# A change to a kernel

A Trainium2 kernel in raw Bass. Each change is traced through the code before it is run; then its result is given, and at the end why.

## The inputs

From the reference program:

~~~python
D_MODEL = 1024
BATCH = 1
SEQ = 512
DEPTH = 1
RET_HEADS = 4
RET_DK = 256
RET_DV = 512
RET_CHUNK = 128
RET_QK_W = RET_HEADS * RET_DK
RET_V_W = RET_HEADS * RET_DV
ATT_GROUPS = ((128, 1), (512, 4), (2048, 16))
N_ATT_GROUPS = len(ATT_GROUPS)
ATT_HEADS_PER_GROUP = 4
ATT_HEAD_DIM = 128
ATT_GROUP_W = ATT_HEADS_PER_GROUP * ATT_HEAD_DIM
N_ATT_HEADS = N_ATT_GROUPS * ATT_HEADS_PER_GROUP
REL_BUCKETS = 32
REL_MAX_DIST = 2048
D_FF = 4 * D_MODEL
N_BRANCHES = 2
RMS_EPS = 1e-6
GN_EPS = 1e-5
ROPE_BASE = 10000.0
IN_SIZES = ([RET_QK_W, RET_QK_W, RET_V_W, RET_V_W]
            + [ATT_GROUP_W] * (3 * N_ATT_GROUPS)
            + [D_MODEL] * N_BRANCHES)
IN_COLS = sum(IN_SIZES)
IN_OFFSETS = [sum(IN_SIZES[:i + 1]) for i in range(len(IN_SIZES) - 1)]
DEPTH_2 = 2
GRID_W = 64
CTX_LEN = 256
N_GROUPS = 4
GROUP_W = D_MODEL // N_GROUPS
HEAD_DIM = 64
N_HEADS = GROUP_W // HEAD_DIM
NA_WIN_ROWS = 8
NA_WIN_COLS = 16
SGU_CHUNK = 128
DIFF_QK_DIM = HEAD_DIM // 2
def setup_inputs(seed=0):
    out = dict(first_inputs(seed))
    for name, value in second_inputs(seed + 1).items():
        if name != "x":
            out[name + "_2"] = value
    return out
def setup_inputs(seed=0):
    import zlib
    import numpy as np
    out = dict(_drawn_inputs(seed))
    spreads = {}
    factors = {'norm1_g': 5.035,
     'ret_gn_g': 8.0,
     'ret_gn_b': 8.0,
     'norm2_g': 3.656,
     'norm1_g_2': 8.0,
     'norm2_g_2': 4.787,
     'na_rpb_2': 38.24,
     'sgu_ln_g_2': 8.0,
     'sgu_ln_b_2': 8.0,
     'sgu_b_2': 8.0,
     'diff_lq1_2': 8.0,
     'diff_lk1_2': 8.0,
     'diff_lq2_2': 8.0,
     'diff_lk2_2': 8.0,
     'diff_subln_g_2': 64.0,
     'final_g_2': 9.058}
    for name, (base, spread) in spreads.items():
        noise = np.random.default_rng([zlib.crc32(name.encode()), seed]).standard_normal(out[name].shape)
        drawn = base * np.exp(spread * noise) if base else spread * noise
        out[name] = __import__('jax').numpy.asarray(drawn.astype(out[name].dtype))
    for name, factor in factors.items():
        out[name] = (out[name] * factor).astype(out[name].dtype)
    return out
~~~

## The kernel

This version passes the check below. Parts that the changes do not touch are left out, as marked.

~~~python
from contextlib import ExitStack
import concourse.bass as bass
from concourse import mybir
F32 = mybir.dt.float32
F32R = mybir.dt.float32r
ALU = mybir.AluOpType
ACT = mybir.ActivationFunctionType
AX = mybir.AxisListType
P = 128
DM = 1024
KT = DM // P
S = 512
SC = 256
FF = 4 * DM
RET_HEADS, RET_DK, RET_DV = 4, 256, 512
# ... lines 16 to 24 left out
UCOLS = 1536
GW = 256
HD = 64
NA_ROWS, NA_COLS, GRID = 8, 16, 64
NB_DR, NB_W = 2 * NA_ROWS - 1, 128
NB_ROW = NB_DR * NB_W
DIFF_D = 32
# ... lines 32 to 82 left out
        self.head, self.tile, self.ctx, self.group, self.pos, self.size = head, tile, of_ctx, group, pos, size
        self.keys = SC if of_ctx else S + SC
def att_items(l):
    its = [Item(h, t, False, h, t, 4) for h in range(4) for t in range(4)]
# ... lines 87 to 89 left out
def build(nc, d, out):
# ... lines 91 to 97 left out
    ctx = ExitStack()
    with ctx:
        def at(name, shape, dtype, offset):
            return nc.alloc_sbuf_tensor_at(name, shape, dtype, offset=offset)
        def sem(name):
            return ctx.enter_context(nc.semaphore(name))
# ... lines 104 to 136 left out
        H0 = o
        hs_hi = at("hs_hi", [P, KT, S], F32R, H0)
        hs_lo = at("hs_lo", [P, KT, S], F32R, H0 + 16384)
        F1 = H0 + 32768
# ... lines 141 to 187 left out
        CX = at("CX", [P, KT, SC], F32, CXO)
# ... lines 189 to 197 left out
        Q2 = F2 + 24576
        naq, nak, dfq, dfk = (at(nm, [P, 2, S], F32, Q2 + 4096 * i) for i, nm in enumerate(("naq", "nak", "dfq", "dfk")))
        naqc, nakc, dfqc, dfkc = (at(nm, [P, 2, SC], F32, Q2 + 16384 + 2048 * i)
# ... lines 201 to 215 left out
        dfk_lo = at("dfk_lo", [P, 2, S], F32R, Q2 + 12288)
        dfkc_lo = at("dfkc_lo", [P, 2, SC], F32R, Q2 + 22528)
        dfkc_hi = at("dfkc_hi", [P, 2, SC], F32R, Q2 + 38560)
# ... lines 219 to 224 left out
        wst = at("wst", [P, 4, P], F32, H0 + 34816)
        ln_gb = at("ln_gb", [P, 2, GW], F32, H0 + 36864)
        cc = at("cc", [P, 2 * P], F32, H0 + 39424)
        rotm = at("rotm", [P, P], F32, H0 + 40448)
        rot_t = [at(f"rot_t{i}", [P, S], F32, H0 + 40960 + 2048 * i) for i in range(2)]
        dfk_hi = at("dfk_hi", [P, 2, S], F32R, H0 + 43008)
        sbb = [at("sbb0", [P, 768], F32, H0 + 25600), at("sbb1", [P, 768], F32, Q2 + 41120)]
        na_bias = at("na_bias", [P, 4, NB_DR - 1, GRID], F32, H0 + 28672)
        qz_hi = [at(f"qz_hi{i}", [P, 2, S], F32R, H0 + 4096 * i) for i in range(2)]
        qz_lo = [at(f"qz_lo{i}", [P, 2, S], F32R, H0 + 8192 + 4096 * i) for i in range(2)]
        nak_hi = at("nak_hi", [P, 2, S], F32R, Q2 + 8192)
        nakc_hi = at("nakc_hi", [P, 2, SC], F32R, Q2 + 20480)
        nak_lo = at("nak_lo", [P, 2, S], F32R, Q2 + 4096)
# ... lines 238 to 243 stand in the diff
        X01 = PS[:, 4:6, :].rearrange("p b n -> p (b n)")[:, 0:768]
        SPAIR = [PS[:, 2 * i:2 * i + 2, :].rearrange("p b n -> p (b n)")[:, 0:768] for i in range(2)]
        S3 = [PS[:, 3 * i:3 * i + 3, :].rearrange("p b n -> p (b n)") for i in range(2)]
        T2 = PS[:, 6:8, :].rearrange("p b n -> p (b n)")[:, 0:768]
        O2 = PS[:, 7, 256:512]
        CB = [C0, C1]
        const_in = sem("const_in")
        vrow_in = sem("vrow_in")
        x_in = sem("x_in")
        rel_in = sem("rel_in")
        w_in = [sem("w_in0"), sem("w_in1")]
        hi_done, lo_done = sem("w_hi_done"), sem("w_lo_done")
        gemm_done, psum_free = sem("gemm_done"), sem("psum_free")
        vec_t = sem("vec_transposed")
        csil_ready, mod_ready = sem("csil_ready"), sem("mod_ready")
        ada0_in = [sem(f"ada0_in{i}") for i in range(4)]
        ada0_sum, ada0_done = sem("ada0_sum"), sem("ada0_done")
        ada_in = [sem("ada_in0"), sem("ada_in1")]
        ada_sum, ada_mm, ada_evac = sem("ada_sum"), sem("ada_mm"), sem("ada_evac")
        av_out, av_in = [sem("av_out0"), sem("av_out1")], [sem("av_in0"), sem("av_in1")]
        xt_done, xt_read = sem("xt_done"), sem("xt_read")
        rel_ready, u_done, u_read, bias_g_in = (sem(s) for s in ("rel_ready", "u_done", "u_read", "bias_g_in"))
        bias_in = [sem(f"bias_in{r}") for r in range(4)]
        u_out = [sem("u_out0"), sem("u_out1")]
        sq_ready, sq_used, std_ready, rstd_ready, nf_ready, nhi_done, hs_ready = (
            sem(s) for s in ("sq_ready", "sq_used", "std_ready", "rstd_ready", "nf_ready", "nhi_done", "hs_ready"))
        x_ready, eps_ready = sem("x_ready"), sem("eps_ready")
        rope_in, decay_in = sem("rope_in"), sem("decay_in")
        roped, s_done, s_masked, pv_done, o_evac, v_centred, gsq_done, var_done, gstd_done, zf_done, zhi_done, zlo_done = (
            sem(s) for s in ("roped", "ret_s_done", "ret_s_masked", "ret_pv_done", "ret_o_evac", "v_centred",
                             "gsq_done", "var_done", "gn_std_done", "z_f32_done", "z_hi_done", "z_lo_done"))
        acc_free = sem("acc_free")
        merged_a = sem("merged_a")
        sc_done, mx_done, exp_done, p_ready, t_done, pt_ready, apv_done, att_hi_done, att_lo_done = (
            sem(s) for s in ("att_scores", "att_max", "att_exp", "att_p", "att_pt_psum", "att_pt",
                             "att_pv", "att_hi", "att_lo"))
        mf_done, mhi_done, mlo_done = sem("merge_f32"), sem("merge_hi"), sem("merge_lo")
        midf_done, midhi_done, midlo_done, y_free = sem("mid_f32"), sem("mid_hi_done"), sem("mid_lo_done"), sem("y_free")
        yt_done, yt_evac, out_done = sem("out_transposed"), sem("out_evac"), sem("out_done")
        v3_t, v2_t, v3_done = sem("vec3_transposed"), sem("vec2_transposed"), sem("vec3_done")
        vrow2_in, lam_in, lam_dot, lam_exp = (sem(n_) for n_ in ("vrow2_in", "lam_in", "lam_dot", "lam_exp"))
        rpb_zero, rpb_in, nb_out = sem("rpb_zero"), [sem("rpb_in0"), sem("rpb_in1")], [sem("nb_out0"), sem("nb_out1")]
        ctx_in, ct_done, ct_read = sem("ctx_in"), sem("ct_done"), sem("ct_read")
        cc_in, rope2_in, ws_in, dft_in, ln_in, bb_in = (
            sem(n_) for n_ in ("cc_in", "rope2_in", "ws_in", "dft_in", "ln_in", "bb_in"))
        f1_done, u_evac, rot_done, rot_read, ws_done, wst_ready, f2_done, f2_read = (
            sem(n_) for n_ in ("f1_done", "u_evac", "rot_done", "rot_read", "ws_done", "wst_ready", "f2_done", "f2_read"))
# ... lines 291 to 303 stand in the diff
        wout2 = d["w_out_2"].rearrange("l (k p) n -> l p k n", p=P)
        wf12 = d["w_ff1_2"].rearrange("l (k p) n -> l p k n", p=P)
        wf22 = d["w_ff2_2"].rearrange("l (k p) n -> l p k n", p=P)
        av_dram = nc.dram_tensor("av_scratch", [2, S, 256], F32, kind="Internal").ap()
        u_dram = nc.dram_tensor("u_scratch", [ATT_HEADS, P, UCOLS], F32, kind="Internal").ap()
# ... lines 309 to 315 left out
        block = ctx.enter_context(nc.Block())
        def feed(sp, load, w1, w2, n0, between=None):
# ... lines 318 to 335 left out
        def _(sp):
            def load(n, par, src, kt=KT):
                if not (isinstance(n, int) and n < 2):
                    sp.wait_ge(lo_done, n - 1)
                sp.dma_start(raw[par][:, 0:kt], src).then_inc(w_in[par], 16)
            def cols(w, c, k0=0, kt=KT):
                return w[:, k0:k0 + kt, bass.ds(c, 256)]
            for name, (r0, rows) in V1.items():
                sp.dma_start(vrow1[r0:r0 + rows], d[name].rearrange("a (r p) -> (a r) p", p=P)).then_inc(vrow_in, 16)
            for name, (r0, rows) in V3.items():
                src = d[name].rearrange("l g p -> (l g) p") if name == "sgu_b_2" else d[name].rearrange("a (r p) -> (a r) p", p=P)
# ... lines 347 to 357 left out
            for l in range(2):
                for name, (r0, rows) in V2.items():
                    src = d[name].rearrange("l (r p) -> l r p", p=P)[l]
# ... lines 361 to 382 left out
            with sp.Fori(1, RET_HEADS) as h:
                sp.wait_ge(s_masked, 4 * h)
                sp.dma_start(decay[:], d["decay"][bass.ds(h, 1)].rearrange("a p s -> (a p) s")).then_inc(decay_in, 16)
# ... lines 386 to 391 left out
            for p_ in range(2):
                n = FU["att0"] + 9 * p_
                for hh in range(2):
                    c = (2 * p_ + hh) * P
                    for g in range(GROUPS):
                        u = n + 6 * hh + g
                        sp.wait_ge(lo_done, u - 1)
                        for qk in range(2):
                            last = sp.dma_start(raw[u % 2][:, :, qk * P:(qk + 1) * P], wqk[:, :, g, qk, c:c + P])
                            last.then_inc(w_in[u % 2], 8 * 2)
                    if hh == 0:
                        for g in range(GROUPS):
                            load(n + 3 + g, (n + 3 + g) % 2, wqk[:, :, g, 2, 256 * p_:256 * p_ + 256])
            for j in range(4):
                load(FU["gate_b"] + j, (FU["gate_b"] + j) % 2, cols(win, GB0 + 256 * j))
            for j in range(4):
                load(FU["att_out"] + j, j % 2, cols(wao, 256 * j, 0, 4), 4)
            for j in range(4):
                load(FU["w_o"] + j, j % 2, cols(wo, 256 * j))
            def load_context():
                sp.wait_ge(gemm_done, R(FU["ff"]))
                sp.dma_start(c_tok[:], d["ctx_2"].rearrange("b (t p) n -> p (b t) n", p=P)).then_inc(ctx_in, 16)
            feed(sp, load, wf1, wf2, FU["ff"], load_context)
            for l in range(2):
# ... lines 416 to 423 stand in the diff
                sp.dma_start(rope2[:], d["rope2"]).then_inc(rope2_in, 16)
                sp.dma_start(ws[:], d["sgu_w_2"][l].rearrange("g p q -> p g q")).then_inc(ws_in, 16)
                for half in range(2):
                    sp.dma_start(dft[:, half], d["dft"][half].rearrange("(t p) n -> p t n", p=P)).then_inc(dft_in, 16)
                for half, name in enumerate(("sgu_ln_g_2", "sgu_ln_b_2")):
# ... lines 429 to 434 stand in the diff
                    for up in range(2):
# ... lines 436 to 442 stand in the diff
                sp.wait_ge(yt_evac, 2 * t + 2)
                sp.dma_start(out.rearrange("b (t p) n -> p (b t) n", p=P)[:, t], x_out[:, t]).then_inc(out_done, 16)
            sp.wait_ge(out_done, 64)
        @block.tensor
        def _(pe):
            def product(dst, lhi, llo, rhi, rlo, start, stop):
                pe.matmul(dst, lhi, rhi, start=start, stop=False)
                pe.matmul(dst, llo, rhi, start=False, stop=False)
                return pe.matmul(dst, lhi, rlo, start=False, stop=stop)
            def gemm(n, par, act_hi, act_lo, kt=KT, tokens=None, ready=None, cact=None, cready=None, sec=0):
# ... lines 453 to 464 left out
                for m in range(0 if by_row_tile else 2):
                    if not (isinstance(n, int) and n < 2):
                        pe.wait_ge(psum_free, R(n - 2, sec) + m + 1)
                    dst = G[2 * par + m]
# ... lines 469 to 472 left out
                    else:
                        for t in range(2):
                            tok = tokens(2 * m + t)
# ... lines 476 to 482 left out
                dst = CB[par]
# ... lines 484 to 519 left out
            for head in range(ATT_HEADS):
                for c in range(3):
# ... lines 522 to 525 left out
                    dst = G[2 + i % 2]
# ... lines 527 to 541 left out
            for a in range(12):
                if a % 4 == 0:
                    pe.wait_ge(ada0_sum, a // 4 + 1)
                w_ = ada0[a // 4][:, 0, (a % 4) * P:(a % 4 + 1) * P]
# ... lines 546 to 563 left out
            def ret_head(h, n, with_out, first=False):
# ... lines 565 to 589 left out
                for e in range(4):
                    if e == 3:
                        pe.wait_ge(o_evac, 4 * h + 1)
                    dst = (X0, X1, C0, X0)[e]
# ... lines 594 to 713 left out
            def attention(l, kind, sems, score, values):
                done_t, pt_ok, p_ok, pv, outs = sems
                its, i0, g0 = att_items(l)
# ... lines 717 to 737 left out
            for l in range(2):
                wc = l == 0
# ... lines 740 to 757 left out
                for t in range(T):
                    if t >= 4:
                        pe.wait_ge(u_evac, 6 * l + t - 3)
                    src, tt = (fo, t) if t < 4 else (foc, t - 4)
# ... lines 762 to 765 left out
                for j in range(4):
                    src = (dfq, dfk)[j // 2]
                    pe.matmul((X0, X1, C0, C1)[j][:], rotm[:], src[:, j % 2, :], start=True, stop=True).then_inc(rot_done, 1)
# ... lines 769 to 774 left out
                for c in range(2):
                    pe.wait_ge(rot_read, 4 * l + c + 1)
# ... lines 777 to 780 left out
                    mm.then_inc(f2_done, 1)
                if wc:
                    pe.wait_ge(rot_read, 3)
                    for c in range(2):
                        for t in range(2):
                            for half in range(2):
                                mm = pe.matmul(C0[:, 256 * c:256 * c + 256], u_f[:, 4 + t, c, half * P:(half + 1) * P],
                                               dft[:, half, t, 0:S:2], start=t + half == 0, stop=t == 1 and half == 1)
                    mm.then_inc(f2_done, 1)
                pe.wait_ge(wst_ready, l + 1)
                pe.wait_ge(vn_ready, l + 1)
                for t in range(T):
                    for g in range(4):
                        c_ = (t % 2) * GW + g * HD
                        mm = pe.matmul(G[1 + t // 2][:, c_:c_ + HD], wst[:, g, :], sgu[:, t, GW + g * HD:GW + (g + 1) * HD],
                                       start=True, stop=True)
# ... lines 797 to 823 stand in the diff
                pe.wait_ge(df_pt, i0 + len(its))
                pe.wait_ge(df_out, att_items(l)[2] + its[-1].group + 1)
                def na_score(i, it):
                    c = it.head // 2
                    tok = slice(it.tile * P, (it.tile + 1) * P)
                    dst = S3[i % 2]
                    if it.pos == 0:
                        pe.wait_ge(nqz_ready, g0 + it.group + 1)
                    if i >= 2:
                        pe.wait_ge(na_exp, i0 + i - 1)
                    q_hi, q_lo = (z[it.head % 2][:, c, tok] for z in (qz_hi, qz_lo))
                    if not it.ctx:
                        product(dst[:, 0:S], q_hi, q_lo, nak_hi[:, c, :], nak_lo[:, c, :], True, True)
                    a_ = 0 if it.ctx else S
                    product(dst[:, a_:a_ + SC], q_hi, q_lo, nakc_hi[:, c, :], nakc_lo[:, c, :], True, True).then_inc(na_s, 1)
                pe.wait_ge(nk_split, 2 * l + 2)
                attention(l, "na", (na_t, na_pt, na_exp, na_pv, na_out), na_score, nav)
                pe.wait_ge(na_out, att_items(l)[2] + its[-1].group + 1)
                j = 0
                y0 = 16 * l
                for st in range(2 if wc else 1):
                    for c in range(2, 8):
# ... lines 846 to 850 left out
                        for t in range(2 if st else 4):
                            tt = t + 4 * st
                            if c < 4:
                                src = sgu[:, tt, GW + (c - 2) * P:GW + (c - 1) * P]
                            elif c < 6:
                                src = sgu[:, tt, (c - 4) * P:(c - 3) * P]
                            else:
                                src = y_diff[:, tt, (c - 6) * P:(c - 5) * P]
# ... lines 859 to 861 left out
                pe.wait_ge(y_lo, y0 + (16 if wc else 8))
# ... lines 863 to 886 left out
        def _(act):
            qk_units = [FU["att0"] + 9 * p_ + 6 * hh + g for p_ in range(2) for hh in range(2) for g in range(3)]
            def hi(n, kt=KT):
                extra = sum(1 for u in qk_units if u <= n and u % 2 == n % 2)
                act.wait_ge(w_in[n % 2], 16 * (n // 2 + 1 + extra))
                if n >= 2:
                    act.wait_ge(gemm_done, R(n - 1))
                act.copy(w_hi[n % 2][:, 0:kt], raw[n % 2][:, 0:kt]).then_inc(hi_done, 1)
# ... lines 895 to 1010 left out
            def bias_row(head, r_):
# ... lines 1012 to 1014 left out
                if r_ == 0:
                    for g in range(2):
                        src = bass.AP(u_dram.tensor, base + 1024 + 256 * g + 127, [[UCOLS - 1, P], [1, P]])
# ... lines 1018 to 1035 left out
            for p_ in range(2):
# ... lines 1037 to 1044 left out
                for j in range(9):
                    hi(n + j + 1)
                    for m in range(2):
                        b_ = evac(n + j, (n + j) % 2, m)
                        if 3 <= j < 6:
                            dst = av[:, 0] if j == 3 else av_raw[j - 4][:]
# ... lines 1051 to 1084 left out
            for j in range(4):
                u = FU["att_out"] + j
                hi(u + 1, 4 if j < 3 else KT)
                for m in range(2):
                    q = 2 * j + m
                    b_ = evac(u, u % 2, m)
# ... lines 1091 to 1096 left out
            for j in range(4):
                u = FU["w_o"] + j
                hi(u + 1)
                for m in range(2):
                    q = 2 * j + m
                    b_ = evac(u, u % 2, m)
# ... lines 1103 to 1125 left out
            def gated(c, n, par, j, gates, nr, sec=0):
                for r_ in range(nr):
# ... lines 1128 to 1132 left out
                    else:
                        for m in range(2):
                            q = 2 * j + m
                            last = act.activation(y_t[2][:, 256 * m:256 * m + 256], CB[par][:, 256 * m:256 * m + 256],
# ... lines 1137 to 1162 left out
            for k in range(KT):
                act.wait_ge(ct_done, k + 1)
                act.copy(CX[:, k, :], G[k % 2][:, 0:SC]).then_inc(ct_read, 1)
# ... lines 1166 to 1168 left out
            for l in range(2):
                wc = l == 0
                T = 6 if wc else 4
                n = FU[f"w_in_{l}"]
                if wc:
                    norm(X, (x_ready, lambda k: 8 + k + 1), unit=n + 1)
                    norm(CX, None, SC, C0)
                else:
                    norm(X, x_tiles(Y0["ff_0"] + 84, 3), unit=n + 1)
                    norm(CX, (y_free, lambda k: 3 + Y0["ff_0"] + 84 + 3 * (k // 2) + 3), SC, C0)
                norm_hi(mod2[l][:, 0, 0:8], hj)
                norm_hi(mod2[l][:, 1, 0:8], hj + 1, hc_hi, SC)
# ... lines 1181 to 1187 stand in the diff
                        act.wait_ge(gemm_done, R(n + u) + r_ + 1)
                        b_ = result_bank(par, r_)
                        if u in fm:
                            dst = fm[u][0][:, r_, :] if r_ < 2 else fm[u][1][:]
                            act.activation(dst, b_[:] if r_ < 2 else b_[:].rearrange("p (m s) -> p m s", m=2), ACT.Copy,
                                           scale={1: HD ** -0.5, 6: DIFF_D ** -0.5}.get(u, 1.0)).then_inc(psum_free, 1)
                        elif u in (4, 5):
                            act.activation(sgu[:, 2 * r_:2 * r_ + 2, GW * (u - 4):GW * (u - 3)],
                                           b_[:].rearrange("p (t n) -> p t n", t=2), ACT.Gelu_apprx_tanh).then_inc(psum_free, 1)
                        else:
                            act.copy((nav if u == 3 else dfv)[:, 2 * r_:2 * r_ + 2, :],
                                     b_[:].rearrange("p (t n) -> p t n", t=2)).then_inc(psum_free, 1)
                for t in range(T):
                    act.wait_ge(f1_done, 6 * l + t + 1)
                    act.copy(u_f[:, t], G[t % 4][:].rearrange("p (c n) -> p c n", c=2)).then_inc(u_evac, 1)
                act.wait_ge(ws_done, l + 1)
# ... lines 1204 to 1231 stand in the diff
                        act.wait_ge(pv, i0 + i)
                    nt = it.keys // P
                    act.copy(pt2[:, 0:nt, :], T2[:, 0:it.keys].rearrange("p (t n) -> p t n", t=nt)).then_inc(pt_ok, 1)
                def df_exps(i, it):
# ... lines 1236 to 1238 left out
                    if it.pos == 0 and it.group > 1:
                        act.wait_ge(df_out, g0 + it.group - 1)
                    for half, (dst, done) in enumerate(((sba[i % 2], df_e1), (sbb[i % 2], df_e2))):
                        act.activation(dst[:, 0:it.keys], S3[i % 2][:, 768 * half:768 * half + it.keys], ACT.Exp,
                                       bias=dneg[:, i % 2, half:half + 1],
                                       accum_out=dden[:, it.group % 2, half, it.pos:it.pos + 1]).then_inc(done, 1)
                df_exps(0, its[0])
# ... lines 1246 to 1259 stand in the diff
                    nqz_his(it)
                act.wait_ge(ss_ready, l + 1)
                act.activation(y_std[:, 0:T, :], y_ss[:, 0:T, :], ACT.Sqrt, bias=eps_t[:, 0:1],
                               scale=1.0 / HD).then_inc(ystd_ready, 1)
                def na_exps(i, it):
# ... lines 1265 to 1267 left out
                    if it.pos == 0 and it.group > 1:
                        act.wait_ge(na_out, g0 + it.group - 1)
                    act.activation(sba[i % 2][:, 0:it.keys], S3[i % 2][:, 0:it.keys], ACT.Exp, bias=stat2[:, i % 2:i % 2 + 1],
                                   accum_out=den[:, it.group % 2, it.pos:it.pos + 1]).then_inc(na_exp, 1)
                na_exps(0, its[0])
                for i in range(N_):
                    if i + 1 < N_:
                        na_exps(i + 1, its[i + 1])
# ... lines 1276 to 1281 stand in the diff
                    w_ = SC if st else S
                    for c in range(8):
                        if c < 2:
                            src = (y_foc if st else y_fo)[:, c, :]
                        else:
                            act.wait_ge(ytp_done, 12 * l + j + 1)
                            src = G[j % 4][:, 0:w_]
                            j += 1
                        act.copy((hc_hi if st else hs_hi)[:, c, :], src).then_inc(y_hi, 1)
# ... lines 1291 to 1306 left out
            for i in range(8):
                act.wait_ge(yt_done, i + 1)
                act.copy(x_out[:, i // 2, (i % 2) * 512:(i % 2) * 512 + 512], G[i % 2][:]).then_inc(yt_evac, 1)
        @block.vector
        def _(dve):
# ... lines 1312 to 1346 left out
            def lo(n, par, kt=KT):
                dve.wait_ge(hi_done, n + 1)
                dve.tensor_tensor(w_lo[par][:, 0:kt], raw[par][:, 0:kt], w_hi[par][:, 0:kt].bitcast(F32),
                                  ALU.subtract).then_inc(lo_done, 1)
            for a in range(3):
                w_ = ada0[a]
                dve.wait_ge(ada0_in[a], 16)
                dve.tensor_tensor(w_[:], w_[:], bass.AP(csil, 0, [csil[:].ap[0], [1, KT], [0, 512]]), ALU.mult)
                for k in (4, 2, 1):
                    dve.drain()
                    last = dve.tensor_tensor(w_[:, 0:k], w_[:, 0:k], w_[:, k:2 * k], ALU.add)
# ... lines 1358 to 1383 left out
            def ada_slot(s, i=None, two=True):
# ... lines 1385 to 1389 left out
                for kk in range(2):
# ... lines 1391 to 1393 left out
                    for v in range(2 if two else 1):
                        c_ = csil2[:, v, k:k + 1] if two else csil[:, k:k + 1]
                        if k == 0:
                            last = dve.tensor_scalar(acc[:, v, :], ada_raw[par][:, kk, :], c_, None, ALU.mult)
                        else:
                            last = dve.scalar_tensor_tensor(out=acc[:, v, :], in0=ada_raw[par][:, kk, :], scalar=c_,
# ... lines 1400 to 1405 left out
            def ada_take2(g, l):
                dve.wait_ge(ada_mm, g + 1)
                c0 = 4 * g - (80 if l else 32)
                for v in range(2):
                    last = dve.tensor_tensor(mod2[l][:, v, bass.ds(c0, 4)], (X1 if l else C1)[:, 4 * v:4 * v + 4],
# ... lines 1411 to 1422 left out
            def z_f32(h):
# ... lines 1424 to 1430 left out
                for e in range(4):
                    last = dve.scalar_tensor_tensor(out=ro[:, e, :], in0=ro[:, e, :], scalar=vec1[:, bass.ds(80 + 4 * h + e, 1)],
# ... lines 1433 to 1609 left out
            def residual(n, j, nr, sec=0):
                for r_ in range(nr):
# ... lines 1612 to 1615 left out
                    else:
                        c_ = CX[:, 2 * j:2 * j + 2, :]
                        dve.tensor_tensor(c_, c_, y_t[2][:].rearrange("p (m s) -> p m s", m=2), ALU.add).then_inc(y_free, 1)
            def feed_forward(n0, end, sec, nr, mf, suffix):
                def part(name, k, i=None):
# ... lines 1621 to 1665 left out
            for l in range(2):
                wc = l == 0
                T = 6 if wc else 4
                n = FU[f"w_in_{l}"]
                scales(l, 0, 8)
                lo(n + 1, (n + 1) % 2)
                norm_rstd()
                norm_apply(X, scale2[:, 0, 0, :], mod2[l][:, 0, 0:8], hj)
                norm_rstd(SC)
# ... lines 1675 to 1681 stand in the diff
                dve.wait_ge(psum_free, R(n + 6))
                for t in range(T):
                    dve.bn_stats(ln_st[:, t, :], sgu[:, t, GW:2 * GW])
                dve.drain()
                for t in range(T):
                    last = dve.bn_aggr(ln_mv[:, t, :], ln_st[:, t, :])
                last.then_inc(mv_ready, 1)
                if wc:
# ... lines 1690 to 1692 left out
                for j in range(4):
                    src = (dfq, dfk)[j // 2][:, j % 2, :]
                    dve.wait_ge(rot_done, 4 * l + j + 1)
                    if j >= 2:
                        dve.drain()
                    dve.tensor_tensor(rot_t[j % 2][:], (X0, X1, C0, C1)[j][:], rope2[:, 1, :], ALU.mult)
# ... lines 1699 to 1704 stand in the diff
                dve.tensor_scalar(subln[:], subln[:], 1.0 - LAM_INIT[l], None, ALU.mult)
                dve.drain()
                for t in range(T):
                    dve.tensor_scalar(sgu[:, t, GW:], sgu[:, t, GW:], ln_mv[:, t, 0:1], ln_rstd[:, t:t + 1],
                                      ALU.subtract, ALU.mult)
                dve.drain()
                v_ = sgu[:, 0:T, GW:]
# ... lines 1712 to 1722 stand in the diff
                        u_ = sgu[:, 2 * tt:2 * tt + 2, g * HD:(g + 1) * HD]
                        src = G[1 + tt][:].rearrange("p (t n) -> p t n", t=2)[:, :, g * HD:(g + 1) * HD]
# ... lines 1725 to 1747 stand in the diff
                    dve.tensor_reduce(dneg[:, i % 2, :], both, AX.X, ALU.max, negate=True).then_inc(df_mx, 1)
                def df_mix(i, it):
                    dve.wait_ge(df_e2, i0 + i + 1)
                    d1, d2 = (dden[:, it.group % 2, half, it.pos:it.pos + 1] for half in range(2))
# ... lines 1752 to 1760 left out
                def take(it, exps, sums, pv, dst, outs):
# ... lines 1762 to 1766 left out
                    dve.tensor_tensor(dst, O2[:, 0:it.size * HD].rearrange("p (t n) -> p t n", t=it.size),
                                      bass.AP(r_.tensor, r_.offset, [*r_.ap, [0, HD]]), ALU.mult).then_inc(outs, 1)
                def df_dst(it):
                    t0 = 4 if it.ctx else 0
# ... lines 1771 to 1773 left out
                def df_squares(it):
                    t0 = 4 if it.ctx else 0
                    dst = df_dst(it)
                    dve.drain()
                    dve.tensor_tensor(y_sq[:, 0:it.size, :], dst, dst, ALU.mult)
                    dve.drain()
                    return dve.tensor_reduce(y_ss[:, t0:t0 + it.size, it.head], y_sq[:, 0:it.size, :], AX.X, ALU.add)
                df_max(0, its[0])
                df_max(1, its[1])
                for i in range(N_):
                    df_mix(i, its[i])
                    ends = i and its[i - 1].pos == its[i - 1].size - 1
                    if ends:
# ... lines 1787 to 1796 stand in the diff
                def mask_bias(h):
                    dve.tensor_tensor(na_bias[:, h], na_bias[:, h], bc(na_mask[:], NB_DR - 1), ALU.add)
                    dve.drain()
                mask_bias(0)
                def na_max(i, it):
                    dve.wait_ge(na_s, i0 + i + 1)
                    if not it.ctx:
                        r0 = 6 - 2 * it.tile
                        dve.tensor_tensor(S3[i % 2][:, 0:S], S3[i % 2][:, 0:S],
                                          na_bias[:, it.head, r0:r0 + 8, :].rearrange("p r c -> p (r c)"), ALU.add)
                        dve.drain()
                    dve.tensor_reduce(stat2[:, i % 2:i % 2 + 1], S3[i % 2][:, 0:it.keys], AX.X, ALU.max,
                                      negate=True).then_inc(na_mx, 1)
                def na_take(it):
                    t0 = 4 if it.ctx else 0
                    take(it, na_exp, den[:, it.group % 2, :], na_pv,
                         sgu[:, t0:t0 + it.size, GW + it.head * HD:GW + (it.head + 1) * HD], na_out)
                def nqz_los(it):
                    dve.wait_ge(nqzhi_done, g0 + it.group + 1)
                    r_ = slice(HD * (it.head % 2), HD * (it.head % 2 + 1))
                    w_ = SC if it.ctx else S
                    dve.tensor_tensor(qz_lo[it.head % 2][r_, it.head // 2, 0:w_], (naqc if it.ctx else naq)[r_, it.head // 2, :],
                                      qz_hi[it.head % 2][r_, it.head // 2, 0:w_].bitcast(F32), ALU.subtract).then_inc(nqz_ready, 1)
                dve.wait_ge(nk_hi, 2 * l + 1)
                dve.tensor_tensor(nak_lo[:], nak[:], nak_hi[:].bitcast(F32), ALU.subtract).then_inc(nk_split, 1)
                nqz_los(first_of[0])
                dve.wait_ge(nk_hi, 2 * l + 2)
                dve.tensor_tensor(nakc_lo[:], nakc[:], nakc_hi[:].bitcast(F32), ALU.subtract).then_inc(nk_split, 1)
# ... lines 1825 to 1828 left out
                for i in range(N_):
                    if i == 0:
# ... lines 1831 to 1835 left out
                        dve.tensor_tensor(yv, yv, bass.AP(rv_.tensor, rv_.offset, [*rv_.ap, [0, HD]]), ALU.mult)
                        dve.drain()
                        dve.tensor_tensor(yv, yv, bc(subln[:], 4 * T), ALU.mult).then_inc(yd_ready, 1)
                    if i and its[i - 1].pos == its[i - 1].size - 1:
                        na_take(its[i - 1])
                    if i + 2 < N_:
                        if its[i + 2].pos == 0 and not its[i + 2].ctx:
                            mask_bias(its[i + 2].head)
                        dve.wait_ge(na_exp, i0 + i + 1)
# ... lines 1845 to 1850 stand in the diff
                for st in range(2 if wc else 1):
                    w_ = SC if st else S
                    for c in range(8):
                        k_ += 1
                        dve.wait_ge(y_hi, k_)
                        if c < 2:
                            src = (y_foc if st else y_fo)[:, c, :]
                        else:
                            src = G[j % 4][:, 0:w_]
                            j += 1
                        dve.tensor_tensor((hc_lo if st else hs_lo)[:, c, :], src, (hc_hi if st else hs_hi)[:, c, :].bitcast(F32),
                                          ALU.subtract).then_inc(y_lo, 1)
# ... lines 1863 to 1881 left out
        def _(pool):
            pool.wait_ge(rpb_zero, 2)
            def nb_load(i):
                if i >= 2:
                    pool.wait_ge(nb_out[i % 2], 16 * (i // 2))
                src = bass.AP(d["na_rpb_2"].tensor, i * NB_DR * (2 * NA_COLS - 1),
                              [[0, GRID], [2 * NA_COLS - 1, NB_DR], [1, 2 * NA_COLS - 1]])
                pool.dma_start(rpb[i % 2][:, :, GRID - NA_COLS:GRID + NA_COLS - 1], src).then_inc(rpb_in[i % 2], 16)
# ... lines 1890 to 1911 left out
def constants():
# ... lines 1913 to 1915 left out
    half = RET_DK // 2
# ... lines 1917 to 1947 left out
    inv = (np.float64(10000.0) ** (-np.arange(nf, dtype=np.float64) / nf)).astype(f)
    t = np.arange(S)
    by_axis = [(t // GRID).astype(f), (t % GRID).astype(f)]
    ang = np.stack([by_axis[(p % DIFF_D) // (2 * nf)] * inv[p % nf] for p in range(P)]).astype(np.float64)
    c["rope2"] = np.stack([np.cos(ang), np.sin(ang)], axis=1).astype(f)
    rot = np.zeros((P, P), f)
# ... lines 1954 to 1956 left out
        else:
            rot[m - nf, m] = 1
    c["rotm"] = rot
    col = np.arange(GRID)
    start = np.clip(col - NA_COLS // 2, 0, GRID - NA_COLS)
    inside = (col[None, :] >= start[:, None]) & (col[None, :] < start[:, None] + NA_COLS)
    c["na_mask"] = np.tile(np.where(inside, 0.0, NEG), (2, 1)).astype(f)
    return c
NAMES = ["x", "c", "w_ada", "b_ada", "norm1_g", "w_in", "rel_bias", "ret_gn_g", "ret_gn_b", "w_ret_out", "w_att_out",
         "w_o", "norm2_g", "w_ff1", "w_ff2", "norm_f_g", "c_2", "ctx_2", "c_ctx_2", "ada_w_2", "ada_b_2", "norm1_g_2",
         "norm2_g_2", "w_in_2", "w_out_2", "na_rpb_2", "sgu_ln_g_2", "sgu_ln_b_2", "sgu_w_2", "sgu_b_2", "diff_lq1_2",
         "diff_lk1_2", "diff_lq2_2", "diff_lk2_2", "diff_subln_g_2", "w_ff1_2", "w_ff2_2", "final_g_2"]
def kernel(**inputs):
    import numpy as np
# ... lines 1971 to 1973 left out
    arrays = {n: np.ascontiguousarray(inputs[n]) for n in NAMES}
# ... lines 1975 to 1982 left out
~~~

## The check

Each version is built for the chip and then run in the instruction-level simulator with its race detector on. The run must end, and the outputs must be finite and agree with the reference within bounds. A version can fail by a data race, a semaphore race, a deadlock, NaN or inf, wrong values, a read of memory that it has not written, or a refusal by the build. The simulator fills memory that was never written with NaN and refuses most reads of bytes that still belong to an earlier tile. The race detector takes semaphore waits and drains, with what follows from them, as order. Queue order serves between TensorE's matmuls and transposes, except in the row-tile case below; on another engine it does not order a compute instruction's write after an earlier compute instruction's read, whatever the distance. It also counts as data races, when nothing orders them, two engines on one PSUM bank and 32-partition quadrant, reads included; two matmuls from different row tiles of one tiling mode into one bank and quadrant; and two Pool instructions in which different Q7 cores both read or both write the same 16 partitions, the cores being counted from each operand's start partition. A wait on an engine's compute instruction covers its earlier compute instructions. Most reads of SBUF or PSUM bytes last written under another tensor's name are refused, padding included.

## Change 1, to the kernel above

~~~diff
--- before.py
+++ after.py
@@ -238,6 +238,13 @@
         nakc_lo = at("nakc_lo", [P, 2, SC], F32R, Q2 + 18432)
         sba = [at(f"sba{i}", [P, 768], F32, H0 + 16384 + 3072 * i) for i in range(2)]
         pt2 = at("pt2", [P, 6, P], F32, H0 + 22528)
+        dfq_hi = at("dfq_hi", [P, 2, S], F32R, F1 + 85152)
+        dfqc_hi = at("dfqc_hi", [P, 2, SC], F32R, F1 + 89248)
+        dfq_lo = at("dfq_lo", [P, 2, S], F32R, Q2 + 8192)
+        dfqc_lo = at("dfqc_lo", [P, 2, SC], F32R, Q2 + 20480)
+        qs = at("qs", [P, 8, S], F32R, 8320)
+        ks = at("ks", [P, 8, S + SC], F32R, 8320 + 16384)
+        qcs = at("qcs", [P, 8, SC], F32R, 8320 + 40960)
         PS = ctx.enter_context(nc.psum_tensor("psum", [P, 8, 512], F32))
         G = [PS[:, i, :] for i in range(4)]
         X0, X1, C0, C1 = (PS[:, i, :] for i in range(4, 8))
@@ -291,13 +298,14 @@
         mv_ready, lnstd_ready, vn_ready, sg_done, sg_out = (
             sem(n_) for n_ in ("ln_stats", "ln_std_ready", "v_normed", "sgu_mm", "sgu_out"))
         (df_s, df_split, df_mx, df_e1, df_e2, df_comb, df_t, df_pt, df_pv, df_out, ss_ready, ystd_ready, yd_ready, df_hi,
-         qzhi_done, qz_ready, nqz_ready, qz_zero, nqzhi_done, nk_hi, nk_split) = (
+         nqz_ready, qz_zero, nqzhi_done, nk_hi, nk_split) = (
             sem(n_) for n_ in ("df_s1", "df_split", "df_max", "df_e1", "df_e2", "df_comb", "df_t", "df_pt", "df_pv", "df_out",
-                               "df_squares", "df_std", "df_normed", "df_hi", "qz_hi_done", "qz_ready", "nqz_ready", "qz_zero",
+                               "df_squares", "df_std", "df_normed", "df_hi", "nqz_ready", "qz_zero",
                                "nqz_hi_done", "nk_hi", "nk_split"))
         na_s, na_mx, na_exp, na_t, na_pt, na_pv, na_out = (
             sem(n_) for n_ in ("na_s", "na_max", "na_exp", "na_t", "na_pt", "na_pv", "na_out"))
         ytp_done, y_hi, y_lo = sem("y_transposed"), sem("y_hi"), sem("y_lo")
+        stacked, stacked_c = [sem("stacked0"), sem("stacked1")], sem("stacked_ctx")
         nb_dram = nc.dram_tensor("nb_scratch", [2, 4, GRID, NB_ROW], F32, kind="Internal").ap()
         wada2 = d["ada_w_2"].rearrange("l (k p) n -> l p k n", p=P)
         win2 = d["w_in_2"].rearrange("l (k p) n -> l p k n", p=P)
@@ -416,8 +424,6 @@
                 n = FU[f"w_in_{l}"]
                 for j in range(9):
                     load(n + j, (n + j) % 2, cols(win2[l], 256 * j))
-                for j in range(2):
-                    load(n + 9 + j, (n + 9 + j) % 2, cols(wout2[l], 256 * j))
                 sp.wait_ge(gemm_done, R(n + 9))
                 sp.dma_start(cc[:], d["cc"]).then_inc(cc_in, 16)
                 sp.dma_start(rotm[:], d["rotm"]).then_inc(cc_in, 16)
@@ -429,6 +435,26 @@
                     sp.dma_start(ln_gb[:, half], bass.AP(d[name].tensor, l * GW, [[0, P], [1, GW]])).then_inc(ln_in, 16)
                 sp.dma_start(subln[:], bass.AP(d["diff_subln_g_2"].tensor, l * HD, [[0, P], [1, HD]])).then_inc(ln_in, 16)
                 sp.dma_start(na_mask[:], d["na_mask"]).then_inc(ln_in, 16)
+                def stack(dst, c0, w, src, quads, a, half, landed):
+                    r0, t0 = 64 * a + 32 * half, 2 * a + half
+                    for q in quads:
+                        sp.dma_start(dst[32 * q:32 * q + 32, t0:8:4, c0:c0 + w].bitcast(F32),
+                                     src[r0:r0 + 32].bitcast(F32)).then_inc(landed, 16)
+                sp.wait_ge(df_split, 4 * l + 3)
+                for a in range(2):
+                    for half in range(2):
+                        stack(ks, 0, S, dfk_hi, (0, 1), a, half, stacked[a])
+                        stack(ks, 0, S, dfk_lo, (2, 3), a, half, stacked[a])
+                        stack(qs, 0, S, dfq_hi, (0, 2), a, half, stacked[a])
+                        stack(qs, 0, S, dfq_lo, (1, 3), a, half, stacked[a])
+                        stack(ks, S, SC, dfkc_hi, (0, 1), a, half, stacked[a])
+                        stack(ks, S, SC, dfkc_lo, (2, 3), a, half, stacked[a])
+                if l == 0:
+                    sp.wait_ge(df_split, 4)
+                    for a in range(2):
+                        for half in range(2):
+                            stack(qcs, 0, SC, dfqc_hi, (0, 2), a, half, stacked_c)
+                            stack(qcs, 0, SC, dfqc_lo, (1, 3), a, half, stacked_c)
                 sp.wait_ge(sg_out, 3 if l == 0 else 5)
                 sp.wait_ge(rot_read, 4 * l + 4)
                 for h in range(4):
@@ -436,7 +462,8 @@
                         src = bass.AP(nb_dram.tensor, (l * 4 + h) * GRID * NB_ROW + (1 - up) * NB_W + GRID - 1,
                                       [[NB_ROW - 1, GRID], [NB_W, NB_DR - 1], [1, GRID]])
                         sp.dma_start(na_bias[up * GRID:(up + 1) * GRID, h], src).then_inc(bb_in, 16)
-                for j in range(2, 4):
+                sp.wait_ge(df_s, 24 if l == 0 else 40)
+                for j in range(4):
                     load(n + 9 + j, (n + 9 + j) % 2, cols(wout2[l], 256 * j))
                 feed(sp, load, wf12[l], wf22[l], n + 13)
             for t in range(4):
@@ -797,27 +824,23 @@
                     if t % 2:
                         mm.then_inc(sg_done, 1)
                 pe.wait_ge(sg_out, 3 * l + T // 2)
-                pe.wait_ge(df_split, 2 * l + 2)
                 pe.wait_ge(f2_read, 3 * l + T // 2)
                 i0, g0 = att_items(l)[1:]
                 def df_score(i, it):
-                    c = it.head // 2
                     tok = slice(it.tile * P, (it.tile + 1) * P)
                     if it.pos == 0:
-                        pe.wait_ge(qz_ready, g0 + it.group + 1)
+                        if it.ctx:
+                            pe.wait_ge(stacked_c, 256)
+                        else:
+                            pe.wait_ge(stacked[it.head % 2], 384 * (l + 1))
                     if i >= 2:
                         pe.wait_ge(df_e2, i0 + i - 1)
                     for half in range(2):
-                        q_hi, q_lo = (z[it.head % 2][:, half, tok] for z in (qz_hi, qz_lo))
-                        if it.ctx:
-                            parts = [(0, dfkc_hi[:, c, :], dfkc_lo[:, c, :])]
-                        else:
-                            cuts = [(0, SC), (SC, S)] if half else [(0, S)]
-                            parts = [(a_, dfk_hi[:, c, a_:b_], dfk_lo[:, c, a_:b_]) for a_, b_ in cuts]
-                            parts.append((S, dfkc_hi[:, c, :], dfkc_lo[:, c, :]))
-                        for a_, k_hi, k_lo in parts:
-                            dst = S3[i % 2][:, 768 * half + a_:768 * half + a_ + k_hi.shape[-1]]
-                            mm = product(dst, q_hi, q_lo, k_hi, k_lo, True, True)
+                        t_ = 2 * it.head + half
+                        q_ = (qcs if it.ctx else qs)[:, t_, tok]
+                        for a_, b_ in ([(S, S + SC)] if it.ctx else [(0, SC), (SC, S + SC)] if half else [(0, S), (S, S + SC)]):
+                            c_ = 768 * half + a_ - (S if it.ctx else 0)
+                            mm = pe.matmul(S3[i % 2][:, c_:c_ + b_ - a_], q_, ks[:, t_, a_:b_], start=True, stop=True)
                     mm.then_inc(df_s, 1)
                 attention(l, "diff", (df_t, df_pt, df_comb, df_pv, df_out), df_score, dfv)
                 its = att_items(l)[0]
@@ -1181,7 +1204,7 @@
                 hj += 2
                 fm = {0: (fo, foc), 1: (naq, naqc), 2: (nak, nakc), 6: (dfq, dfqc), 7: (dfk, dfkc)}
                 for u in range(9):
-                    if u:
+                    if 0 < u < 8:
                         hi(n + u + 1)
                     par = (n + u) % 2
                     for r_ in range(WITH_CTX[n + u]):
@@ -1204,28 +1227,19 @@
                 act.copy(wst[:], G[0][:].rearrange("p (g n) -> p g n", g=4)).then_inc(wst_ready, 1)
                 act.wait_ge(mv_ready, l + 1)
                 act.activation(ln_std[:, 0:T], ln_mv[:, 0:T, 1], ACT.Sqrt, bias=eps_t[:, 0:1]).then_inc(lnstd_ready, 1)
+                for j, (whole, part) in enumerate(((dfq, dfq_hi), (dfk, dfk_hi), (dfkc, dfkc_hi), (dfqc, dfqc_hi))[0:4 if wc else 3]):
+                    if j < 2:
+                        act.wait_ge(rot_read, 4 * l + 2 * j + 2)
+                    act.copy(part[:], whole[:]).then_inc(df_hi, 1)
                 for c in range(2):
                     act.wait_ge(f2_done, 3 * l + c + 1)
                     act.copy(y_fo[:, c, :], (X0, X1)[c][:]).then_inc(f2_read, 1)
                 if wc:
                     act.wait_ge(f2_done, 3)
                     act.mul(y_foc[:], C0[:].rearrange("p (c s) -> p c s", c=2), 2.0 ** 0.5).then_inc(f2_read, 1)
-                act.wait_ge(rot_read, 4 * l + 4)
-                for whole, part in ((dfk, dfk_hi), (dfkc, dfkc_hi)):
-                    act.copy(part[:], whole[:]).then_inc(df_hi, 1)
                 its, i0, g0 = att_items(l)
                 N_ = len(its)
                 first_of = [it for it in its if it.pos == 0]
-                def qz_his(it):
-                    c = it.head // 2
-                    for half in range(2):
-                        r_ = slice(HD * (it.head % 2) + DIFF_D * half, HD * (it.head % 2) + DIFF_D * (half + 1))
-                        w_ = SC if it.ctx else S
-                        last = act.copy(qz_hi[it.head % 2][r_, half, 0:w_], (dfqc if it.ctx else dfq)[r_, c, :])
-                    last.then_inc(qzhi_done, 1)
-                act.wait_ge(qz_zero, l + 1)
-                for it in first_of[0:2]:
-                    qz_his(it)
                 def take_pt(i, it, done_t, pt_ok, pv):
                     act.wait_ge(done_t, i0 + i + 1)
                     if i0 + i:
@@ -1246,14 +1260,13 @@
                 for i in range(N_):
                     if i + 1 < N_:
                         df_exps(i + 1, its[i + 1])
-                    if its[i].pos == its[i].size - 1 and its[i].group + 2 < len(first_of):
-                        qz_his(first_of[its[i].group + 2])
                     take_pt(i, its[i], df_t, df_pt, df_pv)
                 def nqz_his(it):
                     r_ = slice(HD * (it.head % 2), HD * (it.head % 2 + 1))
                     act.copy(qz_hi[it.head % 2][r_, it.head // 2, 0:SC if it.ctx else S],
                              (naqc if it.ctx else naq)[r_, it.head // 2, :]).then_inc(nqzhi_done, 1)
                 act.copy(nak_hi[:], nak[:]).then_inc(nk_hi, 1)
+                act.wait_ge(qz_zero, 4 * (l + 1))
                 nqz_his(first_of[0])
                 act.copy(nakc_hi[:], nakc[:]).then_inc(nk_hi, 1)
                 for it in first_of[1:4]:
@@ -1276,6 +1289,8 @@
                     if its[i].pos == its[i].size - 1 and its[i].group + 4 < len(first_of):
                         nqz_his(first_of[its[i].group + 4])
                     take_pt(i, its[i], na_t, na_pt, na_pv)
+                    if i == 6:
+                        hi(n + 9)
                 act.wait_ge(na_out, g0 + its[-1].group + 1)
                 j = 0
                 for st in range(2 if wc else 1):
@@ -1675,7 +1690,7 @@
                 norm_apply(CX, scale2[:, 0, 1, :], mod2[l][:, 1, 0:8], hj + 1, hc_hi, hc_lo, SC)
                 hj += 2
                 for u in range(9):
-                    if u:
+                    if 0 < u < 8:
                         lo(n + u + 1, (n + u + 1) % 2)
                     if wc:
                         ada_part("w_in_0", u)
@@ -1699,6 +1714,10 @@
                     dve.tensor_tensor(src, src, rope2[:, 0, :], ALU.mult)
                     dve.drain()
                     dve.tensor_tensor(src, src, rot_t[j % 2][:], ALU.add).then_inc(rot_read, 1)
+                for j, (whole, lo_, hi_) in enumerate(((dfq, dfq_lo, dfq_hi), (dfk, dfk_lo, dfk_hi), (dfkc, dfkc_lo, dfkc_hi),
+                                                       (dfqc, dfqc_lo, dfqc_hi))[0:4 if wc else 3]):
+                    dve.wait_ge(df_hi, 4 * l + j + 1)
+                    dve.tensor_tensor(lo_[:], whole[:], hi_[:].bitcast(F32), ALU.subtract).then_inc(df_split, 1)
                 dve.wait_ge(lnstd_ready, l + 1)
                 dve.wait_ge(ln_in, 64 * (l + 1))
                 dve.reciprocal(ln_rstd[:, 0:T], ln_std[:, 0:T])
@@ -1712,11 +1731,6 @@
                 dve.tensor_tensor(v_, v_, bc(ln_gb[:, 0, :], T), ALU.mult)
                 dve.drain()
                 dve.tensor_tensor(v_, v_, bc(ln_gb[:, 1, :], T), ALU.add).then_inc(vn_ready, 1)
-                dve.wait_ge(f2_done, 3 if wc else 5)
-                for z in (*qz_hi, *qz_lo):
-                    last = dve.memset(z[:].bitcast(F32), 0.0)
-                last.then_inc(qz_zero, 1)
-                dve.drain()
                 for tt in range(T // 2):
                     dve.wait_ge(sg_done, 3 * l + tt + 1)
                     for g in range(4):
@@ -1725,23 +1739,9 @@
                         last = dve.scalar_tensor_tensor(out=u_, in0=src, scalar=vec3[:, 24 + 4 * l + g:25 + 4 * l + g], in1=u_,
                                                         op0=ALU.add, op1=ALU.mult)
                     last.then_inc(sg_out, 1)
-                for j, (whole, lo_, hi_) in enumerate(((dfk, dfk_lo, dfk_hi), (dfkc, dfkc_lo, dfkc_hi))):
-                    dve.wait_ge(df_hi, 2 * l + j + 1)
-                    dve.tensor_tensor(lo_[:], whole[:], hi_[:].bitcast(F32), ALU.subtract).then_inc(df_split, 1)
                 its, i0, g0 = att_items(l)
                 N_ = len(its)
                 first_of = [it for it in its if it.pos == 0]
-                def qz_los(it):
-                    dve.wait_ge(qzhi_done, g0 + it.group + 1)
-                    c = it.head // 2
-                    for half in range(2):
-                        r_ = slice(HD * (it.head % 2) + DIFF_D * half, HD * (it.head % 2) + DIFF_D * (half + 1))
-                        w_ = SC if it.ctx else S
-                        last = dve.tensor_tensor(qz_lo[it.head % 2][r_, half, 0:w_], (dfqc if it.ctx else dfq)[r_, c, :],
-                                                 qz_hi[it.head % 2][r_, half, 0:w_].bitcast(F32), ALU.subtract)
-                    last.then_inc(qz_ready, 1)
-                for it in first_of[0:2]:
-                    qz_los(it)
                 def df_max(i, it):
                     dve.wait_ge(df_s, i0 + i + 1)
                     both = S3[i % 2].rearrange("p (h n) -> p h n", h=2)[:, :, 0:it.keys]
@@ -1787,10 +1787,10 @@
                         df_take(its[i - 1])
                     if i + 2 < N_:
                         df_max(i + 2, its[i + 2])
-                    if its[i].pos == its[i].size - 1 and its[i].group + 2 < len(first_of):
-                        qz_los(first_of[its[i].group + 2])
                     if ends:
                         df_squares(its[i - 1])
+                    if i < 4:
+                        dve.memset((*qz_hi, *qz_lo)[i][:].bitcast(F32), 0.0).then_inc(qz_zero, 1)
                 df_take(its[-1])
                 df_squares(its[-1]).then_inc(ss_ready, 1)
                 dve.wait_ge(bb_in, 128 * (l + 1))
@@ -1845,6 +1845,8 @@
                         na_max(i + 2, its[i + 2])
                     if its[i].pos == its[i].size - 1 and its[i].group + 4 < len(first_of):
                         nqz_los(first_of[its[i].group + 4])
+                    if i == 6:
+                        lo(n + 9, (n + 9) % 2)
                 na_take(its[-1])
                 j = 0
                 k_ = 16 * l
~~~

### Trace

1. The hunks in order.
- New SBUF names: `dfq_hi` (F1+85152), `dfqc_hi` (F1+89248), `dfq_lo` (Q2+8192), `dfqc_lo` (Q2+20480), `qs`, `ks`, `qcs` from 8320.
- Semaphores: `qzhi_done`, `qz_ready` go; `stacked[0..1]`, `stacked_c` arrive.
- SP: loads n+9, n+10 removed from the front; `stack` DMAs added; loads n+9..n+12 follow `df_s`.
- PE: the `df_split` wait goes; `df_score` becomes single matmuls on `qs`/`qcs` and `ks` into `S3`.
- ACT: `hi(n+9)` moves to NA trip 6; hi copies move ahead of the `f2_done` waits; `qz_his` goes; the `qz_zero` wait moves.
- DVE: `lo(n+9)` moves likewise; lo subtractions move up; the memsets move into diff trips 0..3; `qz_los` goes.

2. Counts. `df_hi` and `df_split` gain 4 in layer 0 and 3 in layer 1. DVE waits `4 * l + j + 1` = 1..4, then 5..7. SP waits 3, 4, then 7. Each (a, half) makes 6 `stack` calls of 2 DMAs, 192 in all; two halves give 384 per layer, matching `384 * (l + 1)`. `stacked_c`: 4 × 2 × 2 × 16 = 256. Every wait is for the full total, which the Trainium skill ("DMA: Bandwidth & Descriptors") gives as the only safe value. Layer 1's increments follow SP's `df_s` 24 wait, hence PE's layer-0 waits.

3. The constants 24 and 40. The tail of `att_items` is left out. Printed: 16 items, plus 4 heads × 2 context tiles (SC/128) in layer 0, giving 24 and 24+16 = 40, one `df_s` increment each. The numbers agree.

4. Index map. `t0:8:4` picks t0 and t0+4, paired with source dim c = 0, 1, so t = 4c+2a+half. The reader uses `t_ = 2 * it.head + half`, with head = 2c+a: the same. Head 0 half 0: rows 0..31, t 0. Head 1 half 1: rows 96..127, c 0, t 3. Head 3 half 1: rows 96..127, c 1, t 7. The wait `stacked[it.head % 2]` is the semaphore of that a. Quadrants hold q = hi, lo, hi, lo and k = hi, hi, lo, lo, so the 128-row contraction sums all four products; the old form dropped only lo·lo.

5. Is every byte read written under its name? `ks` gets columns 0..512 and 512..768 for four quadrants and eight t in each layer; `qs` likewise; `qcs` only in layer 0, where context items run. The sources are written whole by `act.copy(part[:], whole[:])` and the subtraction before `df_split`.

6. PSUM. Half 0 writes `S3` columns 0..512 and 512..768. Half 1 writes 768..1024 from keys 0..256, then 1024..1536 from keys 256..768, exactly the third bank. Context items write 0..256 and 768..1024 from `ks[:, t_, 512:768]`. No matmul crosses a bank. Two `start=True` writes share the middle bank, but each is start and stop at once, so nothing accumulates.

7. DMA legality. SP is HWDGE and cannot cast, and a float32r destination counts as a cast; both sides carry `.bitcast(F32)`, so the copy is plain. Partitions come from dim 0; the step of 4 rows of t stays inside the partition. On whether a float32r matmul operand may be produced by an fp32 DMA, the Trainium skill does not say; this stays open.

8. What lies under 8320? `qs` ends at 24704, `ks` (24576 bytes) at 49280, `qcs` at 57472: 49152 bytes, the size of six 8 KiB buffers `raw`, `w_hi`, `w_lo`. Their allocation is left out, but the moved loads treat it as that overlay. Do the stack writes overtake old readers? SP passed `gemm_done, R(n + 9)` for PE. `hi(n+8)` precedes the `df_hi` copies on ACT and `lo(n+8)` precedes `df_split` on DVE, so `sp.wait_ge(df_split, 4 * l + 3)` covers both.

9. The reverse direction. `load(n+9)` and `load(n+10)` follow `sp.wait_ge(df_s, 24 ...)`, which covers every read of `qs`, `ks`, `qcs`. `hi(n+9)` waits on `w_in`, `lo(n+9)` on `hi_done` n+10; each rewrites its buffer whole with kt = 8 under the proper name. `load(n+11)` needs `lo_done` n+10, delivered by the moved `lo(n+9)`.

10. In-place splits. `dfq_lo` sits on `dfq` (Q2+4096·2), `dfqc_lo` on `dfqc` (Q2+16384+2048·2). ACT reads `dfq` after `rot_read` 4l+2; DVE overwrites after `df_hi` 4l+1, which also orders its own earlier rope writes. PE's rotation reads are behind `rot_done`. `dfk_hi` covers `rot_t[1]` (H0+43008); its copy waits `rot_read` 4l+4, the last reader. `nak_hi` and `nakc_hi` later overwrite the two lo buffers, after ACT's last `take_pt` on `df_t`, which follows PE's `stacked` waits.

11. Earlier writes. `dfkc_hi` (Q2+38560) and H0+45056..47104 are now written before `f2_done`. Their other tenants, those of F1+85152..91296, and the SBUF total are in lines left out. The PE wait that orders ACT's evacuation of `dfkc` is left out too.

12. Memsets over H0..H0+16384. The `f2_done` wait is gone. Each memset follows `df_mix(i)`, which waits `df_e2`; that exp reads scores issued on PE after the f2 matmuls, and a wait on a PE instruction covers earlier ones. DVE's own earlier reads are behind `dve.drain()`. ACT writes `qz_hi` after `qz_zero, 4 * (l + 1)` = 4, 8; `nqz_los` follows `nqzhi_done`. Rows outside a head stay zero.

13. Other removed waits. The drain after the old memsets: the next DVE instruction waits `sg_done`, which PE raises after `vn_ready`. PE's `df_split`: `dfk_*` is no longer read by PE. ACT's early `qz_zero` wait: `df_exps` depends on `df_mx` from a later DVE instruction (its wait lines are left out).

14. A cycle? ACT: Sqrt, then `rot_read`; DVE raises `mv_ready` and `rot_read` before waiting `df_hi`; PE's f2 needs `rot_read` and neither `df_hi` nor `df_split`. SP issues the `cc`, `ws`, `dft`, `ln` DMAs before its `df_split` wait, and the `bb_in` DMAs before its `df_s` wait. At NA trip 6 DVE has issued `na_max(8)` before blocking in `lo`; ACT's `na_exps(7)` and `take_pt(6)` need nothing later, and `load(n+9)` needs `lo_done` n+8, long met. `hi(n+9)` therefore runs and releases DVE.

15. Weighing. The printed lines show no certain fault. The riskiest new access is the stack DMA over the weight buffers and their reload, closed by `sp.wait_ge(df_split, 4 * l + 3)` and `sp.wait_ge(df_s, 24 if l == 0 else 40)`. Open possibilities, in the order they would be met: a build refusal (step 7, or space), then a race on an unprinted tenant (step 11). The forecast is a pass.

Verdict before the run: it passes the check (chance of passing: 60 in 100).

### Result

The version passed the check. It also gave the right result on a Trainium2 chip.

## Why change 1 passed

A near version read memory that it had not written, or went out of bounds:

~~~text
RuntimeError: Attempt to read data for sbuf tensor qs_214 (id: 171) accessed memory that's potentially conflicting with
  - qs_in_217 (line 101, 
~~~

From that version to this one (the hunks that bear on the fault; 2 others are left out):

~~~diff
--- before.py
+++ after.py
@@ -246,8 +246,4 @@
         ks = at("ks", [P, 8, S + SC], F32R, 8320 + 16384)
         qcs = at("qcs", [P, 8, SC], F32R, 8320 + 40960)
-        qs_in = at("qs_in", [P, 8, S], F32, 8320)
-        ks_in = at("ks_in", [P, 8, S + SC], F32, 8320 + 16384)
-        qcs_in = at("qcs_in", [P, 8, SC], F32, 8320 + 40960)
-        qz_in = at("qz_in", [P, 8, S], F32, H0)
         PS = ctx.enter_context(nc.psum_tensor("psum", [P, 8, 512], F32))
         G = [PS[:, i, :] for i in range(4)]
@@ -443,23 +439,21 @@
                     r0, t0 = 64 * a + 32 * half, 2 * a + half
                     for q in quads:
-                        sp.dma_start(dst[32 * q:32 * q + 32, t0:8:4, c0:c0 + w],
+                        sp.dma_start(dst[32 * q:32 * q + 32, t0:8:4, c0:c0 + w].bitcast(F32),
                                      src[r0:r0 + 32].bitcast(F32)).then_inc(landed, 16)
                 sp.wait_ge(df_split, 4 * l + 3)
                 for a in range(2):
                     for half in range(2):
-                        stack(ks_in, 0, S, dfk_hi, (0, 1), a, half, stacked[a])
-                        stack(ks_in, 0, S, dfk_lo, (2, 3), a, half, stacked[a])
-                        stack(qs_in, 0, S, dfq_hi, (0, 2), a, half, stacked[a])
-                        stack(qs_in, 0, S, dfq_lo, (1, 3), a, half, stacked[a])
-                        stack(ks_in, S, SC, dfkc_hi, (0, 1), a, half, stacked[a])
-                        stack(ks_in, S, SC, dfkc_lo, (2, 3), a, half, stacked[a])
+                        stack(ks, 0, S, dfk_hi, (0, 1), a, half, stacked[a])
+                        stack(ks, 0, S, dfk_lo, (2, 3), a, half, stacked[a])
+                        stack(qs, 0, S, dfq_hi, (0, 2), a, half, stacked[a])
+                        stack(qs, 0, S, dfq_lo, (1, 3), a, half, stacked[a])
+                        stack(ks, S, SC, dfkc_hi, (0, 1), a, half, stacked[a])
+                        stack(ks, S, SC, dfkc_lo, (2, 3), a, half, stacked[a])
                 if l == 0:
                     sp.wait_ge(df_split, 4)
                     for a in range(2):
                         for half in range(2):
-                            stack(qcs_in, 0, SC, dfqc_hi, (0, 2), a, half, stacked_c)
-                            stack(qcs_in, 0, SC, dfqc_lo, (1, 3), a, half, stacked_c)
-                sp.wait_ge(f2_done, 3 if l == 0 else 5)
-                sp.dma_start(qz_in[:], bass.AP(d["zeros"].tensor, 0, [[0, P], [0, 8], [1, S]])).then_inc(qz_zero, 16)
+                            stack(qcs, 0, SC, dfqc_hi, (0, 2), a, half, stacked_c)
+                            stack(qcs, 0, SC, dfqc_lo, (1, 3), a, half, stacked_c)
                 sp.wait_ge(sg_out, 3 if l == 0 else 5)
                 sp.wait_ge(rot_read, 4 * l + 4)
@@ -1796,4 +1790,6 @@
                     if ends:
                         df_squares(its[i - 1])
+                    if i < 4:
+                        dve.memset((*qz_hi, *qz_lo)[i][:].bitcast(F32), 0.0).then_inc(qz_zero, 1)
                 df_take(its[-1])
                 df_squares(its[-1]).then_inc(ss_ready, 1)
~~~

The weakest place is the handover of `qs`, `ks` and `qcs` from the SP DMAs to the matmul in `df_score`. Two rules meet there. The Trainium skill ("DMA: Bandwidth & Descriptors") states that a float32r destination always casts and that casting is SWDGE only, so SP needs an fp32 destination. The check refuses most reads of bytes last written under another tensor's name.

The line `dst[32 * q:32 * q + 32, t0:8:4, c0:c0 + w].bitcast(F32)` with `stack(qs, ...)` meets both rules: the dtype is fp32 and the tensor is still `qs`. For `qs` and `ks`, all four quadrants of the four t of that head parity are written before PE passes `pe.wait_ge(stacked[it.head % 2], 384 * (l + 1))`, where 384 = 2 halves × 6 calls × 2 DMAs × 16.

The near version got fp32 from a second tensor, `at("qs_in", [P, 8, S], F32, 8320)`, on the same bytes. Its message names that pair: a read of `qs_214` conflicting with `qs_in_217`. The instruction is not named; the only printed reader of `qs` is the `df_score` matmul. The bytes there are the same, so this is likely a checker rule rather than a chip fault (not run).

`ks_in`, `qcs_in` and `qz_in` would likely meet the same refusal later (not run). This version zeroes with `dve.memset((*qz_hi, *qz_lo)[i][:].bitcast(F32), 0.0)`, under the names that are read.

The trace in hindsight. Steps 5 and 7 decided it: the bytes are written under the names read, and `.bitcast(F32)` keeps the SP copy plain. Step 15 ranked the weight-buffer overlay as riskiest, while the near version broke on the name rule of step 5.

Step 3 inferred 24 and 40 from a left-out `att_items` tail. Step 8 guessed the tenants under 8320 from the 49152-byte size. Steps 11 and 13 rested on left-out allocations and waits.

The pass settles the build, the space and the unprinted-tenant races as the detector sees them. The chip run settles, for this kernel and these inputs, step 7's doubt about a float32r operand filled by an fp32 DMA.

To carry over. When an SP DMA must fill a float32r tensor from another SBUF tensor, as here, check that the fp32 destination is a `.bitcast(F32)` of the tensor the matmul reads, not a second tensor allocated at the same offset. Apply the same name check to zero fills.
